# Splitting the first weight chunk's load and rounding into two column-group halves at kernel start

A Trainium2 kernel in raw Bass, reviewed for correctness before it was run.

## The reference

~~~python
import math
import jax, jax.numpy as jnp
from jax import lax
import numpy as np
D_MODEL = 1024
BATCH = 1
SEQ = 512
DEPTH = 2
CONV_WIDTH = 3
A_WIDTH = D_MODEL // 2
A_HEADS = 8
B_WIDTH = D_MODEL // 2
POOL_WINDOWS = (2, 4, 8, 16)
N_POOL_GROUPS = len(POOL_WINDOWS)
POOL_GROUP = B_WIDTH // N_POOL_GROUPS
EVEN_IN = 3 * A_WIDTH + B_WIDTH
HEAD_DIM = 64
N_HEADS = D_MODEL // HEAD_DIM
DILATED_PAIRS = ((128, 1), (512, 4), (2048, 16))
N_REL_BUCKETS = 32
REL_MAX_DISTANCE = 2048
D_FF = 2816
EPS = 1e-6
MASK_VALUE = -1e30
N_EVEN = (DEPTH + 1) // 2
N_ODD = DEPTH // 2
kernel_name = "hybrid_conv_pool_dilated_attn_trunk"
def rmsnorm(x, g):
    x32 = x.astype(jnp.float32)
    y = x32 * lax.rsqrt(jnp.mean(x32 * x32, axis=-1, keepdims=True) + EPS)
    return (y * g.astype(jnp.float32)).astype(x.dtype)
def causal_dwconv3(x, w):
    S = x.shape[1]
    xp = jnp.pad(x, ((0, 0), (CONV_WIDTH - 1, 0), (0, 0)))
    y = xp[:, 0:S] * w[0]
    for i in range(1, CONV_WIDTH):
        y = y + xp[:, i:i + S] * w[i]
    return y
def causal_window_mean(p, k):
    S = p.shape[1]
    cs = jnp.cumsum(p, axis=1)
    cs_prev = jnp.pad(cs, ((0, 0), (k, 0), (0, 0)))[:, :S]
    cnt = jnp.minimum(jnp.arange(1, S + 1), k).astype(jnp.float32)[None, :, None]
    return (cs - cs_prev) / cnt
def t5_causal_bucket(dist):
    max_exact = N_REL_BUCKETS // 2
    d = jnp.maximum(dist, 1).astype(jnp.float32)
    large = max_exact + (jnp.log(d / max_exact) / math.log(REL_MAX_DISTANCE / max_exact)
                         * (N_REL_BUCKETS - max_exact)).astype(jnp.int32)
    large = jnp.minimum(large, N_REL_BUCKETS - 1)
    return jnp.where(dist < max_exact, dist, large)
def conv_pool_mixer(xn, w_in, conv_w, pool_w, pool_scale, w_out):
    B, S, _ = xn.shape
    proj = xn @ w_in
    h, gate_b, gate_c, pin = jnp.split(proj, [A_WIDTH, 2 * A_WIDTH, 3 * A_WIDTH], axis=-1)
    ya = gate_b * causal_dwconv3(gate_c * h, conv_w)
    p32 = pin.astype(jnp.float32).reshape(B, S, N_POOL_GROUPS, POOL_GROUP)
    pooled = jnp.stack([causal_window_mean(p32[:, :, g], k)
                        for g, k in enumerate(POOL_WINDOWS)], axis=2) - p32
    yb = jnp.einsum('bsgc,gcd->bsgd', pooled, pool_w.astype(jnp.float32))
    yb = (yb.reshape(B, S, B_WIDTH) * pool_scale.astype(jnp.float32)).astype(xn.dtype)
    return jnp.concatenate([ya, yb], axis=-1) @ w_out
def dilated_branch(q, k, v, rel_table, window, dil):
    B, S, H, E = q.shape
    n = window // dil
    QB = n
    L = S // dil
    nb = -(-L // QB)
    Lp = nb * QB
    def residues(t):
        return jnp.swapaxes(t.reshape(B, L, dil, H, E), 1, 2)
    qr = jnp.pad(residues(q), ((0, 0), (0, 0), (0, Lp - L), (0, 0), (0, 0)))
    kp = jnp.pad(residues(k), ((0, 0), (0, 0), (n, Lp - L), (0, 0), (0, 0)))
    vp = jnp.pad(residues(v), ((0, 0), (0, 0), (n, Lp - L), (0, 0), (0, 0)))
    def key_blocks(t):
        prev = t[:, :, :Lp].reshape(B, dil, nb, QB, H, E)
        cur = t[:, :, n:].reshape(B, dil, nb, QB, H, E)
        return jnp.concatenate([prev, cur], axis=3)
    qb = qr.reshape(B, dil, nb, QB, H, E)
    kb = key_blocks(kp)
    vb = key_blocks(vp)
    a = jnp.arange(QB)[:, None]
    c = jnp.arange(2 * QB)[None, :]
    rel = a + n - c
    key_pos = jnp.arange(nb)[:, None] * QB - n + jnp.arange(2 * QB)[None, :]
    valid = ((rel >= 0) & (rel <= n))[None] & (key_pos >= 0)[:, None, :]
    bias = rel_table.astype(jnp.float32)[t5_causal_bucket(jnp.clip(rel, 0, n) * dil)]
    bias = jnp.transpose(bias, (2, 0, 1))
    s = jnp.einsum('bdnqhe,bdnkhe->bdnhqk', qb, kb) * (HEAD_DIM ** -0.5) + bias
    s = jnp.where(valid[None, None, :, None], s, MASK_VALUE)
    m = jnp.max(s, axis=-1)
    p = jnp.exp(s - m[..., None])
    den = jnp.sum(p, axis=-1)
    m = jnp.swapaxes(m, 3, 4)
    den = jnp.swapaxes(den, 3, 4)
    o = jnp.einsum('bdnhqk,bdnkhe->bdnqhe', p, vb) / den[..., None]
    def from_blocks(t):
        rest = t.shape[5:]
        t = t.reshape((B, dil, Lp, H) + rest)[:, :, :L]
        return jnp.swapaxes(t, 1, 2).reshape((B, S, H) + rest)
    return from_blocks(o), from_blocks(m), from_blocks(den)
def dilated_attention(xn, w_qkv, g_q, g_k, w_o, rel_table):
    B, S, D = xn.shape
    qkv = (xn @ w_qkv).reshape(B, S, 3, N_HEADS, HEAD_DIM).astype(jnp.float32)
    q = rmsnorm(qkv[:, :, 0], g_q)
    k = rmsnorm(qkv[:, :, 1], g_k)
    v = qkv[:, :, 2]
    outs, maxes, dens = [], [], []
    for window, dil in DILATED_PAIRS:
        o, m, den = dilated_branch(q, k, v, rel_table, window, dil)
        outs.append(o)
        maxes.append(m)
        dens.append(den)
    outs = jnp.stack(outs)
    maxes = jnp.stack(maxes)
    dens = jnp.stack(dens)
    wts = dens * jnp.exp(maxes - jnp.max(maxes, axis=0, keepdims=True))
    o = jnp.sum(wts[..., None] * outs, axis=0) / jnp.sum(wts, axis=0)[..., None]
    return o.reshape(B, S, D).astype(xn.dtype) @ w_o
def conv_glu_ffn(xn, w_up, conv_w, conv_b, w_down):
    u = causal_dwconv3(xn @ w_up, conv_w) + conv_b
    gate, up = jnp.split(u, 2, axis=-1)
    return (jax.nn.silu(gate) * up) @ w_down
def setup_inputs(seed: int = 0) -> dict:
    key = jax.random.key(seed)
    ks = jax.random.split(key, 20)
    f32 = jnp.float32
    def nrm(k, shape, scale):
        return jax.random.normal(k, shape, f32) * scale
    return {
        "x": nrm(ks[0], (BATCH, SEQ, D_MODEL), 1.0),
        "rel_bias": nrm(ks[1], (N_REL_BUCKETS, N_HEADS), 0.5),
        "even_norm": 1.0 + nrm(ks[2], (N_EVEN, D_MODEL), 0.02),
        "even_w_in": nrm(ks[3], (N_EVEN, D_MODEL, EVEN_IN), D_MODEL ** -0.5),
        "even_conv_w": nrm(ks[4], (N_EVEN, CONV_WIDTH, A_WIDTH), CONV_WIDTH ** -0.5),
        "even_pool_w": nrm(ks[5], (N_EVEN, N_POOL_GROUPS, POOL_GROUP, POOL_GROUP), POOL_GROUP ** -0.5),
        "even_pool_scale": 1.0 + nrm(ks[6], (N_EVEN, B_WIDTH), 0.02),
        "even_w_out": nrm(ks[7], (N_EVEN, D_MODEL, D_MODEL), D_MODEL ** -0.5),
        "odd_norm": 1.0 + nrm(ks[8], (N_ODD, D_MODEL), 0.02),
        "odd_w_qkv": nrm(ks[9], (N_ODD, D_MODEL, 3 * D_MODEL), D_MODEL ** -0.5),
        "odd_q_norm": 1.0 + nrm(ks[10], (N_ODD, HEAD_DIM), 0.02),
        "odd_k_norm": 1.0 + nrm(ks[11], (N_ODD, HEAD_DIM), 0.02),
        "odd_w_o": nrm(ks[12], (N_ODD, D_MODEL, D_MODEL), D_MODEL ** -0.5),
        "ffn_norm": 1.0 + nrm(ks[13], (DEPTH, D_MODEL), 0.02),
        "ffn_w_up": nrm(ks[14], (DEPTH, D_MODEL, 2 * D_FF), D_MODEL ** -0.5),
        "ffn_conv_w": nrm(ks[15], (DEPTH, CONV_WIDTH, 2 * D_FF), CONV_WIDTH ** -0.5),
        "ffn_conv_b": nrm(ks[16], (DEPTH, 2 * D_FF), 0.02),
        "ffn_w_down": nrm(ks[17], (DEPTH, D_FF, D_MODEL), D_FF ** -0.5),
    }
def reference(x, rel_bias, even_norm, even_w_in, even_conv_w, even_pool_w, even_pool_scale,
              even_w_out, odd_norm, odd_w_qkv, odd_q_norm, odd_k_norm, odd_w_o,
              ffn_norm, ffn_w_up, ffn_conv_w, ffn_conv_b, ffn_w_down):
    for layer in range(DEPTH):
        i = layer // 2
        if layer % 2 == 0:
            x = x + conv_pool_mixer(rmsnorm(x, even_norm[i]), even_w_in[i], even_conv_w[i],
                                    even_pool_w[i], even_pool_scale[i], even_w_out[i])
        else:
            x = x + dilated_attention(rmsnorm(x, odd_norm[i]), odd_w_qkv[i], odd_q_norm[i],
                                      odd_k_norm[i], odd_w_o[i], rel_bias)
        x = x + conv_glu_ffn(rmsnorm(x, ffn_norm[layer]), ffn_w_up[layer], ffn_conv_w[layer],
                             ffn_conv_b[layer], ffn_w_down[layer])
    return x
_drawn_inputs = setup_inputs
def setup_inputs(seed=0):
    import zlib
    import numpy as np
    out = dict(_drawn_inputs(seed))
    spreads = {}
    factors = {'even_pool_scale': 5.192,
     'odd_norm': 8.0,
     'odd_q_norm': 8.0,
     'odd_k_norm': 8.0,
     'ffn_norm': 3.309,
     'ffn_conv_b': 3.44}
    for name, (base, spread) in spreads.items():
        noise = np.random.default_rng([zlib.crc32(name.encode()), seed]).standard_normal(out[name].shape)
        drawn = base * np.exp(spread * noise) if base else spread * noise
        out[name] = __import__('jax').numpy.asarray(drawn.astype(out[name].dtype))
    for name, factor in factors.items():
        out[name] = (out[name] * factor).astype(out[name].dtype)
    return out
~~~

## The kernel before

This version passed the check below.

Parts that the change does not touch are left out, as marked.

~~~python
from contextlib import ExitStack
import math
import numpy as np
import concourse.bass as bass
from concourse import mybir
F32 = mybir.dt.float32
F32R = mybir.dt.float32r
I32 = mybir.dt.int32
ALU = mybir.AluOpType
ACT = mybir.ActivationFunctionType
P = 128
SEQ = 512
D = 1024
KT = D // P
TB = SEQ // P
D_FF = 2816
FT = D_FF // P
A_WIDTH = D // 2
GROUPS = A_WIDTH // P
POOL_WINDOWS = (2, 4, 8, 16)
PAD = max(POOL_WINDOWS)
TAPS = 3
HEAD = 64
PAIRS = D // (2 * HEAD)
LAST = PAIRS - 1
DILATED = ((128, 1), (512, 4), (2048, 16))
BUCKETS = 32
REL_MAX = 2048
EPS = 1e-6
MASKED = -1e30
NVEC = SEQ + 2 * P
RING = 4
SLOT = KT * P
DOWN_SPLIT = (6, 6, 5, 5)
assert sum(DOWN_SPLIT) == FT
FULL = (SLOT,) * RING
DOWN = tuple(n * P for n in DOWN_SPLIT)
QKV = (6 * P,) * RING
U_IN = 0
U_OUT = U_IN + 4 * GROUPS
U_UP0 = U_OUT + KT
U_DOWN0 = U_UP0 + 2 * FT
U_QKV = U_DOWN0 + 4 * KT
U_WO = U_QKV + 4 * PAIRS
U_UP1 = U_WO + KT
U_DOWN1 = U_UP1 + 2 * FT
UNITS = U_DOWN1 + 4 * KT
assert all(u % RING == 0 for u in (U_OUT, U_UP0, U_DOWN0, U_QKV, U_WO, U_UP1, U_DOWN1, UNITS))
C_GAIN = 0
C_QK = C_GAIN + 4 * KT
C_CONVA = C_QK + 2
C_PSCALE = C_CONVA + TAPS * GROUPS
C_FFN = C_PSCALE + GROUPS
C_ONE = C_FFN + 2 * FT * 8
C_HEAD = C_ONE + 1
C_INV = C_HEAD + 2
C_IDENT = C_INV + GROUPS * PAD
NPAR = C_IDENT + P
MIX = 0
POOLED = 8
POOLW = 12
QT = 8
KTILE = 12
KREST = ((8, 9), (14, 15))
VT = 10
PT = 16
VW = 4 * HEAD
SCORES = sum(P * (b + 1) for b in range(TB))
PACK = [(3, 0, 512), (2, 512, 384), (0, 896, 128), (1, 1024, 256)]
MAGIC = float(0x5F3759DF)
WARM = 5
# ... lines 72 to 77 left out
def shape_constants():
    onehot = np.zeros((BUCKETS, SEQ), np.float32)
    count = np.full((2 * PAIRS, NVEC), MASKED, np.float32)
    for y in range(P - 1, P - 1 + SEQ):
        dist = y - (P - 1)
        n = sum(dist % dil == 0 and dist <= window for window, dil in DILATED)
        if n:
            onehot[relative_bucket(dist), dist] = 1.0
# ... lines 86 to 94 left out
def trunk(nc, xt, params, onehot, count, rel, poolw, w_in, w_out, w_up, w_down, w_qkv, w_o, out):
    bias_rows = nc.dram_tensor("bias_rows", [2 * PAIRS, NVEC], F32, kind="Internal").ap()
    with ExitStack() as ctx:
        def sb(name, shape, dt=F32):
            return ctx.enter_context(nc.sbuf_tensor(name, shape, dt))
        def sem(name):
            return ctx.enter_context(nc.semaphore(name))
# ... lines 102 to 105 left out
        bl = sb("bl", [P, FT, SEQ], F32R)
        raw = [sb(f"raw{s}", [P, SLOT]) for s in range(RING)]
        wh = [sb(f"wh{s}", [P, SLOT], F32R) for s in range(RING)]
        wl = [sb(f"wl{s}", [P, SLOT], F32R) for s in range(RING)]
        kept_h = sb("kept_h", [P, 2, P], F32R)
# ... lines 111 to 142 left out
        bank = [ctx.enter_context(nc.psum_tensor(f"bank{b}", [P, SEQ], F32)) for b in range(4)]
        spt = ctx.enter_context(nc.psum_tensor("spt", [P, 3 * SEQ], F32))
        obank = ctx.enter_context(nc.psum_tensor("obank", [P, SEQ], F32))
# ... lines 146 to 159 left out
        s_raw = [sem(f"s_raw{s}") for s in range(RING)]
        s_raw_a = [sem("s_raw_a0"), sem("s_raw_a1")]
        s_hi_a = [sem("s_hi_a0"), sem("s_hi_a1")]
        s_lo_a = [sem("s_lo_a0"), sem("s_lo_a1")]
        s_first = sem("s_first")
# ... lines 165 to 216 left out
        s_e = sem("s_e")
        s_p = sem("s_p")
        s_pt = sem("s_pt")
        s_pth = sem("s_pth")
        s_ptl = sem("s_ptl")
        s_pv = sem("s_pv")
        s_oh = sem("s_oh")
        s_of = sem("s_of")
        s_ol = sem("s_ol")
        s_kept = sem("s_kept")
        s_wo0 = sem("s_wo0")
        s_store = sem("s_store")
        def col(c):
            return par[:, bass.ds(c, 1)] if not isinstance(c, int) else par[:, c:c + 1]
        def tile(buf, k):
            if isinstance(k, int):
                return buf[:, k, :]
            return buf[:, bass.ds(k, 1), :].rearrange("p a t -> p (a t)")
        def plain(ap):
            return ap.bitcast(F32)
        ident = par[:, C_IDENT:C_IDENT + P]
        def chunk(buf, kk):
            return buf[:].rearrange("p (j k n) -> p j k n", j=4, k=2)[:, :, kk, :]
        def half(h):
            return slice(h * HEAD, (h + 1) * HEAD)
        def spread(view, dims):
            return bass.AP(tensor=view.tensor, offset=view.offset, ap=[view.ap[0]] + dims)
        bhf = bh[:, :, :].rearrange("p a t -> p (a t)")
        blf = bl[:, :, :].rearrange("p a t -> p (a t)")
        def v_tile(pair):
            n = pair % 3
            at = VT * SEQ + n * TB * VW if n < 2 else PT * SEQ + SCORES
            return blf[:, at:at + TB * VW]
        def v_heads(pair, t, lo):
            start, step = t * VW + (HEAD if lo else 0), HEAD if lo else 3 * HEAD
            return spread(v_tile(pair)[:, start:start + 1], [[step, 2], [1, HEAD]])
        def heads_of(buf, which):
            return spread(buf[:, which * P:which * P + 1], [[2 * P, TB], [HEAD, 2], [1, HEAD]])
        def factors(row, which):
            c = 2 * which
            return spread(small[:, row, c:c + 1], [[4, TB], [1, 2], [0, HEAD]])
        def v_part(b):
            return bank[b][:, 2 * P:3 * P].rearrange("q (h c) -> q h c", h=2)
        def token_bank(pair, t):
            return t if pair == 0 else t % 2
        def token_done(eng, pair, t):
            if t < TB - 1:
                eng.wait_ge(s_tok, pair * (TB - 1) + t + 1)
            else:
                eng.wait_ge(s_unit, U_QKV + pair * 4 + 4)
        assert VT * SEQ + 2 * TB * VW <= KREST[1][0] * SEQ and PT * SEQ + SCORES + TB * VW <= FT * SEQ
        assert QT + 4 <= KTILE and KTILE + 4 <= PT
        assert all(MIX + PAIRS <= k < VT or VT + TB <= k < PT for pair in KREST for k in pair)
        pth = bhf[:, PT * SEQ:PT * SEQ + SCORES]
        ptl = blf[:, PT * SEQ:PT * SEQ + SCORES]
        block = ctx.enter_context(nc.Block())
        @block.sync
        def _(sp):
            def load(u, s, dst, src, first=False):
                if not first:
                    sp.wait_ge(s_lo, u - RING + 1)
                sp.dma_start(dst, src).then_inc(s_raw[s], 16)
            def pick(w, i):
                return w[bass.ds(i, 1)].rearrange("a p n -> (a p) n")
            def x_load(k):
                sp.dma_start(x[:, k, :], xt[:, k, :]).then_inc(s_xin[k], 16)
            def first_rows(k0, k1):
                return w_in[0:4, :, k0 * P:k1 * P].rearrange("j p n -> p j n")
            def half_load(u, kk, done):
                sp.dma_start(chunk(raw[u], kk), first_rows(2 * u + kk, 2 * u + kk + 1)).then_inc(done, 16)
            def pair_load(u):
                dst = raw[u][:].rearrange("p (j n) -> p j n", j=4)
                sp.dma_start(dst, first_rows(2 * u, 2 * u + 2)).then_inc(s_raw[u], 16)
            sp.dma_start(par[:, 0:C_FFN], params[:, 0:C_FFN]).then_inc(s_par, 16)
            for u in range(2):
                x_load(2 * u)
                half_load(u, 0, s_raw_a[u])
                x_load(2 * u + 1)
                half_load(u, 1, s_raw[u])
            x_load(4)
            pair_load(2)
            x_load(5)
            x_load(6)
            pair_load(3)
            x_load(7)
            sp.dma_start(par[:, C_FFN:], params[:, C_FFN:]).then_inc(s_par_b, 16)
            for dst, src in ((oh_sb[0:BUCKETS, :], onehot), (bv_sb[0:2 * PAIRS, :], count),
                             (rel_sb[0:BUCKETS, :], rel)):
                sp.dma_start(dst, src).then_inc(s_setup, 16)
            sp.dma_start(poolraw, poolw).then_inc(s_pool, 16)
            for u in range(2):
                sp.wait_ge(s_lo_a[u], 1)
            with sp.Fori(1, GROUPS) as i:
                for s in range(RING):
                    load(U_IN + i * 4 + s, s, raw[s][:], pick(w_in, i * 4 + s))
            def residual_loads(base, w):
                with sp.Fori(0, KT // RING) as i:
                    for s in range(RING):
                        load(base + i * 4 + s, s, raw[s][:], pick(w, i * 4 + s))
            def ffn_loads(layer, up, down):
                with sp.Fori(0, FT // 2) as i:
                    for s in range(RING):
                        load(up + i * 4 + s, s, raw[s][:], pick(w_up, i * 4 + (layer * 2 * FT + s)))
                with sp.Fori(0, KT) as i:
                    at = 0
                    for s, n in enumerate(DOWN_SPLIT):
                        load(down + i * 4 + s, s, raw[s][:, 0:n * P],
                             pick(w_down[:, :, at * P:(at + n) * P], i + layer * KT))
                        at += n
            residual_loads(U_OUT, w_out)
            ffn_loads(0, U_UP0, U_DOWN0)
            with sp.Fori(0, PAIRS) as i:
                pair = w_qkv[bass.ds(i, 1)].rearrange("a p (w n) -> (a p) w n", w=3)
                for s in range(RING):
                    load(U_QKV + i * 4 + s, s, raw[s][:, 0:6 * P].rearrange("p (w n) -> p w n", w=3),
                         pair[:, :, 2 * s * P:(2 * s + 2) * P])
            residual_loads(U_WO, w_o)
            ffn_loads(1, U_UP1, U_DOWN1)
            for n in range(KT):
                sp.wait_ge(s_x, 3 * KT + n + 1)
                sp.dma_start(out[n], x[:, n, :]).then_inc(s_store, 16)
            sp.wait_ge(s_store, 16 * KT)
        @block.gpsimd
        def _(pool):
            def rest(u, s, n=SLOT):
                pool.wait_ge(s_hi, u + 1)
                nc.gpsimd.tensor_tensor(wl[s][:, 0:n], raw[s][:, 0:n], plain(wh[s][:, 0:n]),
                                        ALU.subtract).then_inc(s_lo, 1)
            def rests(first, end, sizes):
                with pool.Fori(0, (end - first) // RING) as i:
                    for s in range(RING):
                        rest(i * RING + (first + s), s, sizes[s])
            def rest_first(u, kk):
                return nc.gpsimd.tensor_tensor(chunk(wl[u], kk), chunk(raw[u], kk), plain(chunk(wh[u], kk)),
                                               ALU.subtract)
            pool.wait_ge(s_hi, 1)
            rest_first(0, 1).then_inc(s_lo, 1)
            pool.wait_ge(s_hi_a[1], 1)
            rest_first(1, 0).then_inc(s_lo_a[1], 1)
            pool.wait_ge(s_hi, 2)
            rest_first(1, 1).then_inc(s_lo, 1)
            for s in range(2, RING):
                rest(s, s)
            rests(RING, U_DOWN0, FULL)
            rests(U_DOWN0, U_QKV, DOWN)
            rests(U_QKV, U_WO, QKV)
            rests(U_WO, U_DOWN1, FULL)
            rests(U_DOWN1, UNITS, DOWN)
        @block.scalar
        def _(act):
            def round_unit(q, s, first=False, n=SLOT):
                act.wait_ge(s_raw[s], (q + 1) * 16)
                if not first:
                    act.wait_ge(s_unit, q * RING + (s - RING + 1))
                nc.scalar.activation(wh[s][:, 0:n], raw[s][:, 0:n], ACT.Copy).then_inc(s_hi, 1)
            def ahead(base, i, j, sizes=FULL):
                s = (j + 3) % RING
# ... lines 374 to 392 left out
            def round_chunk(u, kk):
                return nc.scalar.activation(chunk(wh[u], kk), chunk(raw[u], kk), ACT.Copy)
            act.wait_ge(s_par, 16)
            round_first(0)
# ... lines 397 to 400 left out
            round_first(2)
            act.wait_ge(s_raw_a[1], 16)
            round_chunk(1, 0).then_inc(s_hi_a[1], 1)
            square_first(1)
            round_first(3)
# ... lines 406 to 422 left out
            for g in range(GROUPS):
                if g == 0:
                    keep_rstd(1)
                else:
                    ahead(U_IN, g, 0)
                    ahead(U_IN, g, 1)
# ... lines 429 to 444 left out
            def residual(norm, base):
                steps = range(KT) if norm == 1 else (None, 3, 4, None, None, 5, 6, 7)
                for n, m in enumerate(steps):
                    if m is not None:
# ... lines 449 to 498 left out
            def round_weights(pair, s):
                first = U_QKV + pair * RING
                round_unit(first // RING, s, n=QKV[s] if pair < PAIRS else SLOT)
            def evacuate(pair, t):
                b = token_bank(pair, t)
# ... lines 504 to 530 left out
            def keep_w_o(n):
                act.wait_ge(s_lo, U_WO + n + 1)
                at = slice((KT - 1) * P, KT * P)
                nc.scalar.activation(kept_h[:, n, :], plain(wh[n][:, at]), ACT.Copy).then_inc(s_kept, 1)
                nc.scalar.activation(kept_l[:, n, :], plain(wl[n][:, at]), ACT.Copy).then_inc(s_kept, 1)
            def round_output(pair, h):
# ... lines 537 to 616 left out
            copy_k(LAST, 0)
            round_k(LAST, 0)
            round_k(LAST, 1)
            exponentials(LAST - 1, 1)
            copy_k(LAST, 1)
            round_output(LAST - 1, 0)
            round_q(LAST, 0)
            round_pt(2 * LAST - 1)
            round_q(LAST, 1)
            exponentials(LAST, 0)
            round_output(LAST - 1, 1)
            round_pt(2 * LAST)
            exponentials(LAST, 1)
            round_output(LAST, 0)
            ahead(U_WO, 0, 1)
            round_pt(2 * LAST + 1)
            ahead(U_WO, 0, 2)
            round_output(LAST, 1)
            residual(3, U_WO)
            ffn(1, U_UP1, U_DOWN1)
        @block.vector
        def _(dve):
            steps = Steps(dve, s_small)
            link = steps.link
            def rsqrt(width, finish):
                v, half, t = (small[:, n, 0:width] for n in range(3))
                y = small[:, 4, 0:width]
                g = guess[:, 0:width]
                link(nc.vector.tensor_scalar(g, v.bitcast(I32), -0.5, MAGIC, ALU.mult, ALU.add))
                link(nc.vector.tensor_scalar(half, v, -0.5, None, ALU.mult))
                last = g.bitcast(F32)
                for n in range(3):
                    link(nc.vector.tensor_tensor(t, last, last, ALU.mult))
                    link(nc.vector.tensor_tensor(t, t, half, ALU.mult))
                    if n < 2:
                        link(nc.vector.scalar_tensor_tensor(y, t, 1.5, last, ALU.add, ALU.mult))
                    last = y
                finish(t, y)
            def clear_acc():
                nc.vector.memset(acc[:], 0.0).then_inc(s_acc, 1)
            def prep(norm, k):
                rest_x(norm, k)
                add_squares(norm, k, sq[:])
            def rest_x(norm, k):
                dve.wait_ge(s_xh, k + (norm * KT + 1))
                nc.vector.scalar_tensor_tensor(tile(xl, k), tile(x, k), col(k + (C_GAIN + norm * KT)),
                                               plain(tile(xh, k)), ALU.mult, ALU.subtract).then_inc(s_xl, 1)
            def add_squares(norm, k, squares):
                dve.wait_ge(s_sq, k + (norm * KT + 1))
                dve.wait_ge(s_acc, k + (norm * (KT + 1) + 1))
                nc.vector.tensor_tensor(acc[:], acc[:], squares, ALU.add).then_inc(s_acc, 1)
            def norm_rsqrt(norm):
                dve.wait_ge(s_ms, norm + 1)
                link(nc.vector.tensor_scalar(small[:, 0, 0:TB], nbank[:, 0:TB], EPS, None, ALU.add))
                if norm == 2:
                    link(nc.vector.tensor_scalar(epsv[:], small[:, 0, 0:TB], EPS, None, ALU.mult))
                rsqrt(TB, lambda t, y: nc.vector.scalar_tensor_tensor(
                    small[:, 3, 0:TB], t, 1.5, y, ALU.add, ALU.mult).then_inc(s_rn, 1))
            def add_first(k, total):
                dve.wait_ge(s_sq, k + 1)
                dve.wait_ge(s_acc, k + 1)
                nc.vector.tensor_tensor(total, first_acc, sq_first[k % len(sq_first)], ALU.add).then_inc(s_acc, 1)
            link(nc.vector.memset(gate[:], 0.0))
            clear_acc()
            link(nc.vector.memset(first_acc, 0.0))
            link(nc.vector.memset(zc[:, 0:2], 0.0))
            for buf in (pin, pa):
                link(nc.vector.memset(buf[:, 0:PAD], 0.0))
            dve.wait_ge(s_par, 16)
            link(nc.vector.tensor_scalar(gqs[:], col(C_QK), HEAD ** -0.5, None, ALU.mult))
            dve.wait_ge(s_raw_a[0], 16)
            nc.vector.tensor_copy(chunk(wh[0], 0), chunk(raw[0], 0)).then_inc(s_hi_a[0], 1)
            rest_x(0, 0)
            dve.wait_ge(s_hi_a[0], 1)
            nc.vector.tensor_tensor(chunk(wl[0], 0), chunk(raw[0], 0), plain(chunk(wh[0], 0)),
                                    ALU.subtract).then_inc(s_lo_a[0], 1)
            rest_x(0, 1)
            for k in range(2, KT):
                rest_x(0, k)
                add_first(k - 2, first_acc)
            add_first(KT - 2, first_acc)
            add_first(KT - 1, acc[:])
            norm_rsqrt(0)
            def bias_vectors():
                dve.wait_ge(s_setup, 48)
                dve.wait_ge(s_bvmm, 1)
                open_part = bv_sb[0:2 * PAIRS, P - 1:P - 1 + SEQ]
                nc.vector.tensor_tensor(open_part, obank[0:2 * PAIRS, :], open_part, ALU.add).then_inc(s_bv, 1)
                dve.wait_ge(s_bv, 1)
                link(nc.vector.memset(pb[:, 0:PAD], 0.0))
            def rest_pool_weights():
                dve.wait_ge(s_pwh, 1)
                nc.vector.tensor_tensor(bl[:, POOLW, :], poolraw, plain(bh[:, POOLW, :]),
                                        ALU.subtract).then_inc(s_pwl, 1)
            dve.wait_ge(s_rstd, 1)
            for g in range(GROUPS):
                def scaled(dst, j):
                    if g == 0 and j < 3:
                        dve.wait_ge(s_first, j + 1)
                    else:
                        dve.wait_ge(s_unit, U_IN + 4 * g + j + 1)
                    return nc.vector.tensor_tensor(dst, bank[j][:], rstd[:], ALU.mult)
                scaled(hs, 0).then_inc(s_inev, 1)
                scaled(cs, 1).then_inc(s_inev, 1)
                dve.wait_ge(s_inev, 4 * g + 2)
                nc.vector.tensor_tensor(zc[:, 2:], hs, cs, ALU.mult).then_inc(s_zc, 1)
                dve.wait_ge(s_cv, g + 1)
                for tap in (1, 0):
                    link(nc.vector.scalar_tensor_tensor(cv, zc[:, tap:tap + SEQ], col(C_CONVA + TAPS * g + tap),
                                                        cv, ALU.mult, ALU.add))
                scaled(cs, 2).then_inc(s_inev, 1)
                dve.wait_ge(s_inev, 4 * g + 3)
                nc.vector.tensor_tensor(ya, cs, cv, ALU.mult).then_inc(s_ya, 1)
                dve.wait_ge(s_yah, g + 1)
                nc.vector.tensor_tensor(bl[:, MIX + g, :], ya, plain(bh[:, MIX + g, :]),
                                        ALU.subtract).then_inc(s_yal, 1)
                scaled(pin[:, PAD:], 3).then_inc(s_inev, 1)
                dve.wait_ge(s_inev, 4 * g + 4)
                src, n = pin, 1
                for step in range(g + 1):
                    dst = (pa, pb)[step % 2]
                    link(nc.vector.tensor_tensor(dst[:, PAD:], src[:, PAD:], src[:, PAD - n:PAD - n + SEQ], ALU.add))
                    src, n = dst, 2 * n
                assert n == POOL_WINDOWS[g]
                link(nc.vector.scalar_tensor_tensor(pooled, src[:, PAD:], 1.0 / n, pin[:, PAD:],
                                                    ALU.mult, ALU.subtract))
                inv = par[:, C_INV + g * PAD:C_INV + (g + 1) * PAD]
                link(nc.vector.tensor_tensor(small[:, 0, :], src[:, PAD:2 * PAD], inv, ALU.mult))
                nc.vector.tensor_tensor(pooled[:, 0:PAD], small[:, 0, :], pin[:, PAD:2 * PAD],
                                        ALU.subtract).then_inc(s_pd, 1)
                dve.wait_ge(s_pdh, g + 1)
                nc.vector.tensor_tensor(bl[:, POOLED + g, :], pooled, plain(bh[:, POOLED + g, :]),
                                        ALU.subtract).then_inc(s_pdl, 1)
                if g == 0:
                    bias_vectors()
                    rest_pool_weights()
            for g in range(GROUPS):
                dve.wait_ge(s_ybh, g + 1)
                nc.vector.scalar_tensor_tensor(bl[:, MIX + GROUPS + g, :], bank[g][:], col(C_PSCALE + g),
                                               plain(bh[:, MIX + GROUPS + g, :]),
                                               ALU.mult, ALU.subtract).then_inc(s_ybl, 1)
            def add_residual(n, used, block_bank, done=s_unit):
                dve.wait_ge(done, used)
                nc.vector.tensor_tensor(tile(x, n), block_bank, tile(x, n), ALU.add).then_inc(s_x, 1)
# ... lines 761 to 763 left out
            def residual(phase, base):
                start_norm(phase + 1)
                for n in range(KT):
                    if phase == 2 and n < 2:
                        add_residual(n, n + 1, wo_bank[n], s_wo0)
                    else:
                        add_residual(n, base + n + 1, (wo_bank if phase == 2 else out_bank)[n])
                    if n:
                        prep(phase + 1, n - 1)
                prep(phase + 1, KT - 1)
                norm_rsqrt(phase + 1)
            def ffn(layer, up, down):
# ... lines 776 to 811 left out
                if layer == 0:
# ... lines 813 to 821 left out
                    norm_rsqrt(2)
                else:
                    with dve.Fori(0, KT // 2) as i:
                        for j in range(2):
# ... lines 826 to 954 left out
            rest_k(LAST, 1)
            rest_q(LAST, 0)
            rest_pt(2 * LAST - 1)
            rest_output(LAST - 1, 0)
            scores(LAST, 0)
            rest_q(LAST, 1)
            probabilities(LAST, 0)
            rest_output(LAST - 1, 1)
            rest_pt(2 * LAST)
            scores(LAST, 1)
            probabilities(LAST, 1)
            rest_output(LAST, 0)
            rest_pt(2 * LAST + 1)
            rest_output(LAST, 1)
            residual(2, U_WO)
            ffn(1, U_UP1, U_DOWN1)
        @block.tensor
        def _(pe):
            mm = nc.tensor.matmul
            def product(dst, s, at, hi, lo, first, last):
                w = slice(at * P, (at + 1) * P)
                mm(dst, wh[s][:, w], hi, start=first, stop=False)
                mm(dst, wh[s][:, w], lo, start=False, stop=False)
                return mm(dst, wl[s][:, w], hi, start=False, stop=last)
            def unit_ready(u):
                pe.wait_ge(s_lo, u + 1)
            def project(dst, u, s, buf_h=xh, buf_l=xl, at=0):
                unit_ready(u)
                for k in range(KT):
                    last = product(dst, s, k, buf_h[:, at + k, :], buf_l[:, at + k, :], k == 0, k == KT - 1)
                last.then_inc(s_unit, 1)
            def norm_stats(norm):
                pe.wait_ge(s_acc, (norm + 1) * (KT + 1))
                for b in range(TB):
                    last = mm(nbank[:, b:b + 1], acc[:, b * P:(b + 1) * P], col(C_ONE), start=True, stop=True)
                last.then_inc(s_ms, 1)
            def norm_spread(norm):
                pe.wait_ge(s_rn, norm + 1)
                for b in range(TB):
                    r = spread(small[:, 3, b:b + 1], [[0, P]])
                    last = nc.tensor.transpose(nbank[:, b * P:(b + 1) * P], r, ident)
                last.then_inc(s_bc, 1)
            def first_two(norm, u, late=False):
                for k in range(KT):
                    pe.wait_ge(s_xl, norm * KT + k + 1)
                    if not late and k == 4:
                        norm_stats(norm)
                    if not late and k == KT - 1:
                        norm_spread(norm)
                    for n in range(2):
                        if k == 0:
                            unit_ready(u + n)
                        last = product(bank[n][:], n, k, xh[:, k, :], xl[:, k, :], k == 0, k == KT - 1)
                        if k == KT - 1:
                            last.then_inc(s_unit, 1)
            pe.wait_ge(s_small, 1)
            for n in range(WARM):
                mm(obank[:, 0:SEQ // 2], spread(gate[:], [[0, P]]), spread(gate[:], [[0, SEQ // 2]]),
                   start=True, stop=True)
            def first_weight(buf, j, k):
                at = (2 * j + k % 2) * P
                return buf[k // 2][:, at:at + P]
            for k in range(KT - 2):
                early = k < 4 and k % 2 == 0
                pe.wait_ge(s_xh, k + 1)
                if early:
                    pe.wait_ge(s_hi_a[k // 2], 1)
                else:
                    pe.wait_ge(s_hi, k // 2 + 1)
                for j in range(4):
                    mm(bank[j][:], first_weight(wh, j, k), xh[:, k, :], start=k == 0, stop=False)
                pe.wait_ge(s_xl, k + 1)
                for j in range(4):
                    mm(bank[j][:], first_weight(wh, j, k), xl[:, k, :], start=False, stop=False)
                if early:
                    pe.wait_ge(s_lo_a[k // 2], 1)
                else:
                    unit_ready(U_IN + k // 2)
                for j in range(4):
                    last = mm(bank[j][:], first_weight(wl, j, k), xh[:, k, :], start=False, stop=False)
                if k % 2:
                    last.then_inc(s_unit, 1)
            def first_end(j):
                for k in range(KT - 2, KT):
                    mm(bank[j][:], first_weight(wh, j, k), xh[:, k, :], start=False, stop=False)
                    mm(bank[j][:], first_weight(wh, j, k), xl[:, k, :], start=False, stop=False)
                    last = mm(bank[j][:], first_weight(wl, j, k), xh[:, k, :], start=False, stop=k == KT - 1)
                last.then_inc(s_first if j < 3 else s_unit, 1)
            pe.wait_ge(s_xl, KT)
            unit_ready(U_IN + 3)
            first_end(0)
            pe.wait_ge(s_par_b, 16)
            norm_stats(0)
            first_end(1)
            first_end(2)
            norm_spread(0)
            first_end(3)
            pe.wait_ge(s_setup, 48)
            mm(obank[0:2 * PAIRS, :], rel_sb[0:BUCKETS, :], oh_sb[0:BUCKETS, :],
               start=True, stop=True).then_inc(s_bvmm, 1)
            with pe.Fori(1, GROUPS) as i:
                for j in range(4):
                    pe.wait_ge(s_inev, i * 4 + (j - 3))
                    project(bank[j][:], i * 4 + (U_IN + j), j)
            pe.wait_ge(s_bv, 1)
            unit_ready(U_OUT)
            unit_ready(U_OUT + 1)
            def out_tile(k):
                for n in range(2):
                    last = product(rbank[n], n, k, bh[:, MIX + k, :], bl[:, MIX + k, :], k == 0, k == KT - 1)
                    if k == KT - 1:
                        last.then_inc(s_unit, 1)
            for g in range(GROUPS):
                pe.wait_ge(s_yal, g + 1)
                out_tile(g)
            pe.wait_ge(s_pwl, 1)
            for g in range(GROUPS):
                pe.wait_ge(s_pdl, g + 1)
                pe.wait_ge(s_inev, 4 * GROUPS - 3 + g)
                w = slice(g * P, (g + 1) * P)
                moving = (bh[:, POOLED + g, :], bl[:, POOLED + g, :])
                mm(bank[g][:], bh[:, POOLW, w], moving[0], start=True, stop=False)
                mm(bank[g][:], bh[:, POOLW, w], moving[1], start=False, stop=False)
                mm(bank[g][:], bl[:, POOLW, w], moving[0], start=False, stop=True).then_inc(s_yb, 1)
            for g in range(GROUPS):
                pe.wait_ge(s_ybl, g + 1)
                out_tile(GROUPS + g)
            for n in range(2, KT):
                if n >= 4:
                    pe.wait_ge(s_x, n - 3)
                project(out_bank[n], U_OUT + n, n % RING, bh, bl, MIX)
            def up_part(j, k0, k1):
                for k in range(k0, k1):
                    last = product(bank[j][:], j, k, xh[:, k, :], xl[:, k, :], k == 0, k == KT - 1)
                return last
            def ffn(layer, up, down):
                norm = 2 * layer + 1
                late = layer == 1
                first_two(norm, up, late)
                if late:
                    norm_stats(norm)
# ... lines 1096 to 1098 left out
                    up_part(2, 5, KT).then_inc(s_unit, 1)
                else:
                    project(bank[2][:], up + 2, 2)
                project(bank[3][:], up + 3, 3)
# ... lines 1103 to 1125 left out
            def token_product(b, t, k):
                dst = bank[b][:, 0:3 * P].rearrange("q (w n) -> q w n", w=3)
                rows = slice(t * P, (t + 1) * P)
                mm(dst, xh[:, k, rows], pair_weights(wh, k), start=k == 0, stop=False)
                mm(dst, xh[:, k, rows], pair_weights(wl, k), start=False, stop=False)
                return mm(dst, xl[:, k, rows], pair_weights(wh, k), start=False, stop=k == KT - 1)
            def bank_free(pair, t):
                if pair == 1 and t < 2:
                    pe.wait_ge(s_vl, t + 1)
                elif pair:
                    pe.wait_ge(s_vl, pair * TB + t - 1)
            def tokens(pair, n, k0, k1):
                for k in range(k0, k1):
                    if n == 0 and k % 2 == 0:
                        unit_ready(U_QKV + pair * 4 + k // 2)
                    for t in (2 * n, 2 * n + 1):
                        if k == 0:
                            bank_free(pair, t)
                        last = token_product(token_bank(pair, t), t, k)
                    if n and k % 2:
                        last.then_inc(s_unit, 1)
            def tokens_end(pair, n):
# ... lines 1148 to 1151 left out
                for t in (2 * n, 2 * n + 1):
                    for k in (KT - 2, KT - 1):
                        last = token_product(token_bank(pair, t), t, k)
                    last.then_inc(s_tok if t < TB - 1 else s_unit, 1)
            def first_tokens():
                for k in range(KT - 2):
# ... lines 1158 to 1168 left out
            def turn(pair, which):
                if which:
                    pe.wait_ge(s_kn, pair + 1)
                    pe.wait_ge(s_kl, 2 * pair)
                else:
                    pe.wait_ge(s_qn, pair + 1)
                    pe.wait_ge(s_ql, 2 * pair)
# ... lines 1176 to 1182 left out
            def score_blocks(pair, h):
# ... lines 1184 to 1188 left out
                for n, (b, at, w) in enumerate(PACK):
                    if n < 2 and head:
                        pe.wait_ge(s_ptl, head * 2 + (n - 1))
                    q = slice(b * P, (b + 1) * P)
# ... lines 1193 to 1204 left out
            def outputs(pair, h):
# ... lines 1206 to 1210 left out
                for j in range(TB):
# ... lines 1212 to 1215 left out
                    for n, pt in enumerate((pth, ptl)):
                        last = mm(obank[:, j * P:SEQ], v_tile(pair)[:, at_v:at_v + P], pt[:, at:at + w],
                                  start=j == 0 and n == 0, stop=j == TB - 1 and n == 1)
                last.then_inc(s_pv, 1)
            def stage(p):
# ... lines 1221 to 1258 left out
            def wo_part(n, k0, k1):
                if k0 == 0:
                    unit_ready(U_WO + n)
                for k in range(k0, k1):
                    pe.wait_ge(s_ol, 2 * k + 2)
                    last = product(bank[n][:], n, k, bh[:, MIX + k, :], bl[:, MIX + k, :], k == 0, k == KT - 1)
                if k1 == (KT if n > 1 else KT - 1):
                    last.then_inc(s_unit, 1)
            transposes(2 * LAST - 2)
# ... lines 1268 to 1344 left out
def build(nc, shapes):
    ins = [nc.dram_tensor(name, shape, F32, kind="ExternalInput").ap() for name, shape in shapes.items()]
    out = nc.dram_tensor("out_t", [KT, P, SEQ], F32, kind="ExternalOutput").ap()
# ... lines 1348 to 1380 left out
~~~

## The change

The change shortens the time before the first matmul. The first 128-row chunk of unit 0 used to arrive as one DMA covering four column groups and was rounded by one Vector copy. It now arrives as two DMAs of two groups each, and Vector rounds each half as it lands. The Tensor engine starts groups 0 and 1 after the first half and waits for the second half only before group 2.

~~~diff
--- before.py
+++ after.py
@@ -283,15 +283,21 @@
             def first_rows(k0, k1):
                 return w_in[0:4, :, k0 * P:k1 * P].rearrange("j p n -> p j n")
             def half_load(u, kk, done):
                 sp.dma_start(chunk(raw[u], kk), first_rows(2 * u + kk, 2 * u + kk + 1)).then_inc(done, 16)
+            def quarter_load(j0):
+                sp.dma_start(chunk(raw[0], 0)[:, j0:j0 + 2, :], first_rows(0, 1)[:, j0:j0 + 2, :]).then_inc(s_raw_a[0], 16)
             def pair_load(u):
                 dst = raw[u][:].rearrange("p (j n) -> p j n", j=4)
                 sp.dma_start(dst, first_rows(2 * u, 2 * u + 2)).then_inc(s_raw[u], 16)
             sp.dma_start(par[:, 0:C_FFN], params[:, 0:C_FFN]).then_inc(s_par, 16)
             for u in range(2):
                 x_load(2 * u)
-                half_load(u, 0, s_raw_a[u])
+                if u:
+                    half_load(u, 0, s_raw_a[u])
+                else:
+                    quarter_load(0)
+                    quarter_load(2)
                 x_load(2 * u + 1)
                 half_load(u, 1, s_raw[u])
             x_load(4)
             pair_load(2)
@@ -683,12 +689,14 @@
             for buf in (pin, pa):
                 link(nc.vector.memset(buf[:, 0:PAD], 0.0))
             dve.wait_ge(s_par, 16)
             link(nc.vector.tensor_scalar(gqs[:], col(C_QK), HEAD ** -0.5, None, ALU.mult))
-            dve.wait_ge(s_raw_a[0], 16)
-            nc.vector.tensor_copy(chunk(wh[0], 0), chunk(raw[0], 0)).then_inc(s_hi_a[0], 1)
+            for n in range(2):
+                dve.wait_ge(s_raw_a[0], 16 * (n + 1))
+                nc.vector.tensor_copy(chunk(wh[0], 0)[:, 2 * n:2 * n + 2, :],
+                                      chunk(raw[0], 0)[:, 2 * n:2 * n + 2, :]).then_inc(s_hi_a[0], 1)
             rest_x(0, 0)
-            dve.wait_ge(s_hi_a[0], 1)
+            dve.wait_ge(s_hi_a[0], 2)
             nc.vector.tensor_tensor(chunk(wl[0], 0), chunk(raw[0], 0), plain(chunk(wh[0], 0)),
                                     ALU.subtract).then_inc(s_lo_a[0], 1)
             rest_x(0, 1)
             for k in range(2, KT):
@@ -1021,8 +1029,10 @@
                     pe.wait_ge(s_hi_a[k // 2], 1)
                 else:
                     pe.wait_ge(s_hi, k // 2 + 1)
                 for j in range(4):
+                    if k == 0 and j == 2:
+                        pe.wait_ge(s_hi_a[0], 2)
                     mm(bank[j][:], first_weight(wh, j, k), xh[:, k, :], start=k == 0, stop=False)
                 pe.wait_ge(s_xl, k + 1)
                 for j in range(4):
                     mm(bank[j][:], first_weight(wh, j, k), xl[:, k, :], start=False, stop=False)
~~~

## The check

The check is the build for the chip, then a run in the instruction-level simulator with its race detector on. The run must end, and the outputs must be finite and agree with the reference within bounds. The ways it can end:

A. it passes
B. a data race: two accesses to the same memory (SBUF, PSUM or DRAM) that nothing orders, a PSUM bank conflict among them
C. a semaphore race: a wait that different increments can meet, or an increment or clear that is not ordered with a wait and can change what the wait sees
D. deadlock or hang: instructions wait on each other for ever, whether the build finds the cycle, the simulator stops, or the run times out
E. NaN or inf turns up in an output or on the way
F. wrong values: finite, but they differ from the reference by more than the check allows
G. a read of memory that was never written or still holds another tile's data, or an access out of bounds
H. the build refuses the kernel: no space, an operand or instruction that the hardware rules do not allow, or a check of the builder such as low-precision accumulation
I. the chip stops the program with an error

## The review, before the run

**Load semaphore `s_raw_a[0]` (least trusted).**
- Before, one DMA added 16 and Vector waited for 16, which was the full count.
- Now `quarter_load(0)` and `quarter_load(2)` are issued back to back on the sync queue. Both end in `.then_inc(s_raw_a[0], 16)`, and no wait stands between them. The final count is 32.
- Vector's loop waits with `dve.wait_ge(s_raw_a[0], 16 * (n + 1))`, so 16 and then 32.
- The wait for 32 is sound, because only both DMAs complete can give 32.
- The wait for 16 is not sound. Each quarter spans 128 partitions, 2 groups and 128 fp32 columns (128 KiB), and is spread over 16 DMA engines that each post +1.
- A value of 16 can be 16+0, 10+6 or even 0+16. Under 10+6, the copy of `chunk(raw[0], 0)[:, 0:2, :]` reads bytes that may not have landed.
- The Trainium skill page "DMA: Bandwidth & Descriptors" describes this case. Two DMAs in flight on one semaphore let an intermediate wait pass early, and the issuing queue gives no completion order.
- Issue order on the sync engine therefore does not close the suspicion.

**How the rest of the kernel treats DMA semaphores.**
- `s_setup` takes three DMAs and is waited on only at 48.
- `s_store` is waited on only at `16 * KT`.
- `s_xin[k]` is one semaphore per tile.
- `s_raw[s]` gets its next DMA only after `sp.wait_ge(s_lo, u - RING + 1)`, so the previous load has already been consumed.
- No visible code waits on a partial count with two DMAs outstanding. The new wait for 16 is the first, and a race detector that checks which increments can meet a wait should report it.

**`s_hi_a[0]`.**
- There are two Vector increments, from copies on one in-order engine. `s_inev` already uses intermediate values this way.
- Tensor waits for 1 before groups 0 and 1, and for 2 at `k == 0 and j == 2`. The `xl` pass and the later chunks follow that wait. Safe.
- `k == 2` uses `s_hi_a[1]`, which is unchanged.

**`wl[0]` chunk 0.** The subtraction waits for `s_hi_a[0]` at 2, so both copies have finished. Vector has passed the wait for 32 by then, so `raw[0]` chunk 0 is complete. Tensor still waits for `s_lo_a[0]` at 1. Safe.

**Shapes and layout.** `chunk` gives `[128, 4, 128]` with a group stride of 256. Group j starts at column 256·j, which matches `first_weight` with `at = (2 * j + k % 2) * P` at k = 0. The slices `0:2` and `2:4` cover all four groups once, and source and destination are both `[128, 2, 128]`. The two DMAs write disjoint bytes. Safe.

**Reuse of `raw[0]`.** The next load into it still follows `sp.wait_ge(s_lo_a[u], 1)` and the `s_lo` wait. Safe.

**Deadlock.** Both quarter DMAs are issued unconditionally before any sync wait, so 32 is always reached and both Vector increments occur. No new cycle appears.

**PSUM.** The four banks receive the same matmuls in the same order, with `start=k == 0` per bank. The extra wait only delays the matmuls that follow it.

**Numerics.** The rounding copy and the subtraction are the same per element as before. If every DMA landed in time, the results would be identical.

**Other waiters.** The visible Scalar code waits only on `s_raw_a[1]`. Some early Scalar lines are left out. A wait there on `s_raw_a[0]` at 16 would now have the same weakness.

The repair is a separate semaphore for each quarter.

Chances: A 12%, B 6%, C 76%, D 1%, E 1%, F 1%, G 2%, H 1%, I 0%.

Forecast: C.

## The result

The version failed with a semaphore race.

~~~text
SemaphoreRace: DVE (I-1982) waits for semaphore $119 s_raw_a0 >= 16, which can be met by SP (I-54) (incremented it to 16) and also by SP (I-55) (incremented it to 32): on hardware the wait may pass after either.
~~~

## The repair

A later version passed the same check. Against the failing version:

~~~diff
--- before.py
+++ after.py
@@ -153,18 +153,19 @@
         s_par_b = sem("s_par_b")
         s_xin = [sem(f"s_xin{n}") for n in range(KT)]
         s_pool = sem("s_pool")
         s_setup = sem("s_setup")
         s_bvmm = sem("s_bvmm")
         s_bv = sem("s_bv")
         s_rows = sem("s_rows")
         s_raw = [sem(f"s_raw{s}") for s in range(RING)]
         s_raw_a = [sem("s_raw_a0"), sem("s_raw_a1")]
+        s_raw_q = [sem("s_raw_q0"), sem("s_raw_q1")]
         s_hi_a = [sem("s_hi_a0"), sem("s_hi_a1")]
         s_lo_a = [sem("s_lo_a0"), sem("s_lo_a1")]
         s_first = sem("s_first")
         s_hi = sem("s_hi")
         s_lo = sem("s_lo")
         s_unit = sem("s_unit")
         s_x = sem("s_x")
         s_xh = sem("s_xh")
         s_xl = sem("s_xl")
@@ -279,19 +280,19 @@
             def pick(w, i):
                 return w[bass.ds(i, 1)].rearrange("a p n -> (a p) n")
             def x_load(k):
                 sp.dma_start(x[:, k, :], xt[:, k, :]).then_inc(s_xin[k], 16)
             def first_rows(k0, k1):
                 return w_in[0:4, :, k0 * P:k1 * P].rearrange("j p n -> p j n")
             def half_load(u, kk, done):
                 sp.dma_start(chunk(raw[u], kk), first_rows(2 * u + kk, 2 * u + kk + 1)).then_inc(done, 16)
             def quarter_load(j0):
-                sp.dma_start(chunk(raw[0], 0)[:, j0:j0 + 2, :], first_rows(0, 1)[:, j0:j0 + 2, :]).then_inc(s_raw_a[0], 16)
+                sp.dma_start(chunk(raw[0], 0)[:, j0:j0 + 2, :], first_rows(0, 1)[:, j0:j0 + 2, :]).then_inc(s_raw_q[j0 // 2], 16)
             def pair_load(u):
                 dst = raw[u][:].rearrange("p (j n) -> p j n", j=4)
                 sp.dma_start(dst, first_rows(2 * u, 2 * u + 2)).then_inc(s_raw[u], 16)
             sp.dma_start(par[:, 0:C_FFN], params[:, 0:C_FFN]).then_inc(s_par, 16)
             for u in range(2):
                 x_load(2 * u)
                 if u:
                     half_load(u, 0, s_raw_a[u])
                 else:
@@ -685,19 +686,19 @@
             link(nc.vector.memset(gate[:], 0.0))
             clear_acc()
             link(nc.vector.memset(first_acc, 0.0))
             link(nc.vector.memset(zc[:, 0:2], 0.0))
             for buf in (pin, pa):
                 link(nc.vector.memset(buf[:, 0:PAD], 0.0))
             dve.wait_ge(s_par, 16)
             link(nc.vector.tensor_scalar(gqs[:], col(C_QK), HEAD ** -0.5, None, ALU.mult))
             for n in range(2):
-                dve.wait_ge(s_raw_a[0], 16 * (n + 1))
+                dve.wait_ge(s_raw_q[n], 16)
                 nc.vector.tensor_copy(chunk(wh[0], 0)[:, 2 * n:2 * n + 2, :],
                                       chunk(raw[0], 0)[:, 2 * n:2 * n + 2, :]).then_inc(s_hi_a[0], 1)
             rest_x(0, 0)
             dve.wait_ge(s_hi_a[0], 2)
             nc.vector.tensor_tensor(chunk(wl[0], 0), chunk(raw[0], 0), plain(chunk(wh[0], 0)),
                                     ALU.subtract).then_inc(s_lo_a[0], 1)
             rest_x(0, 1)
             for k in range(2, KT):
                 rest_x(0, k)
~~~

## Which parts matter

Each of these was run through the same check:

- only the part of the repair at lines 162 to 162 (from `s_hi_a = [sem("s_hi_a0"), sem("s_hi_a1")]`) of the failing version: failed with a semaphore race, as before
- the repair without its part at lines 288 to 288 (from `sp.dma_start(chunk(raw[0], 0)[:, j0:j0 + 2, :], first_rows(0, 1)[:, j0`) of the failing version: deadlocked ("DeadlockException: Deadlock detected! / simulate(): machine quiescent with 43 timeline(s) still parked — deadlock: /   core 0 I-1982: parked on SemWait { wait: SyncWait { sync_type: semaphore, id: 121, ant_name: Some("s_raw_q0"), wait_mode: sem_ge_imm, wait_value: Some(16), wait_reg: None }, receive_overhead_ns: 7 }")
- the repair without its part at lines 694 to 694 (from `dve.wait_ge(s_raw_a[0], 16 * (n + 1))`) of the failing version: deadlocked ("DeadlockException: Deadlock detected! / simulate(): machine quiescent with 43 timeline(s) still parked — deadlock: /   core 0 I-1982: parked on SemWait { wait: SyncWait { sync_type: semaphore, id: 119, ant_name: Some("s_raw_a0"), wait_mode: sem_ge_imm, wait_value: Some(16), wait_reg: None }, receive_overhead_ns: 7 }")

## Why

**The fault.** The two halves of the first chunk are loaded by `quarter_load(0)` and `quarter_load(2)`, issued on the sync queue with no wait between them. Both end in `.then_inc(s_raw_a[0], 16)`. Vector then runs `dve.wait_ge(s_raw_a[0], 16 * (n + 1))`, which is 16 for n = 0 and 32 for n = 1.

The value 32 needs both DMAs. The value 16 needs only sixteen increments, and nothing in the kernel says which DMA they come from.

The tool's message states this. I-1982 is the Vector wait for 16, so it is the n = 0 trip. I-54 and I-55 are the two SP instructions that raise `s_raw_a0` to 16 and to 32. Those totals belong to the order that was simulated. If increments of the second DMA supply part of the 16, the copy of `chunk(raw[0], 0)[:, 0:2, :]` can start before its own half has landed.

Before the change one DMA incremented the semaphore, so 16 could mean only one thing. Issue order on one queue does not restore that meaning. The Trainium skill page "DMA: Bandwidth & Descriptors" says completion is not first-in, first-out per issuing engine. It also says that two DMAs in flight on one semaphore can fill each other's count.

**The repair.** Three lines act together:
- `s_raw_q = [sem("s_raw_q0"), sem("s_raw_q1")]` declares one semaphore per half.
- `.then_inc(s_raw_q[j0 // 2], 16)` sends j0 = 0 to the first and j0 = 2 to the second.
- `dve.wait_ge(s_raw_q[n], 16)` waits for the full count of the half that the next copy reads.

Each of these two waits now has exactly one DMA that can meet it. This is a cure and does not merely quiet the checker, because the wait for 16 now proves that the right bytes are present.

**What the part runs show.**
- The declaration alone still races, since nothing uses the new semaphores.
- Without the `then_inc` line, Vector waits on `s_raw_q0` while both DMAs still increment `s_raw_a[0]`. I-1982 parks on `s_raw_q0` at 16.
- Without the wait line, both DMAs increment the new semaphores and I-1982 parks on `s_raw_a0` at 16.

In both deadlocks the loads precede the copy in the data flow and sit on another engine. No second instruction holds Vector back: nothing shown increments the semaphore it waits for. The remaining parked timelines are not identified by the text printed.

So the `then_inc` line and the wait line are both needed and must change together. The repair without the declaration was not run; the other two lines name `s_raw_q`, so it cannot stand without it.

**What played no part.** The repair leaves alone the two increments of `s_hi_a[0]`, the Vector wait for 2 on it, the Tensor wait at `k == 0 and j == 2`, and the slices of `chunk`. The repaired version passes with all of them.

**Not settled.** No run shows wrong values from this race. A single wait for 32 before both copies should also remove the ambiguity, at the cost of the overlap; not run.

## On a chip

Yes, by the skill page "DMA: Bandwidth & Descriptors", which reports stale data seen on trn2 when two DMAs in flight shared one semaphore. Here Vector could round bytes of `raw[0]` that have not landed into `wh[0]`, and Tensor would multiply with them; the later subtraction puts the difference into `wl[0]`, and how far that makes up for it is not shown. No chip run of this kernel is shown.

## The review in hindsight

The review named the fault and the letter. The deciding step was to ask what a count of 16 proves once two DMAs are outstanding: "A value of 16 can be 16+0, 10+6 or even 0+16." It set this against the wait for 32, which it cleared because "only both DMAs complete can give 32".

It also refused the tempting excuse that both loads leave one queue in order: "Issue order on the sync engine therefore does not close the suspicion." The comparison with `s_setup`, waited on only at 48, and `s_store`, waited on only at `16 * KT`, showed that the new wait broke a pattern the visible code kept.

The repair it proposed, "a separate semaphore for each quarter", is the one that passed. It argued from per-engine counts, partial ones among them, while the tool reported the two whole DMAs as rival sources; both describe the same ambiguity.

## What to carry to other kernels

When one DMA is split in two so that a consumer can start early, give each part its own semaphore. Where DMAs share a semaphore, check that each wait is at the total of all the DMAs that may by then have been issued on it, or that the next DMA is issued only after the wait for the earlier one has passed. For every wait on a DMA count, list the DMAs that may be in flight and ask whether another of them could supply the increments. Move the increment and its wait to the new semaphore together: moving only one of them deadlocked here.
